# A change to a kernel

A Trainium2 kernel in raw Bass. Each change is traced through the code before it is run; then its result is given, and at the end why.

## The inputs

From the reference program:

~~~python
D_MODEL = 1024
BATCH = 1
SEQ = 256
DEPTH = 2
N_MIXERS = 2
SB_HEADS = 16
SB_HEAD_DIM = D_MODEL // SB_HEADS
SB_BLOCK = 128
RET_HEADS = 4
RET_QK_DIM = D_MODEL // RET_HEADS
RET_V_DIM = 2 * D_MODEL // RET_HEADS
RET_CHUNK = 128
ROPE_BASE = 10000.0
MLP_HIDDEN = 4 * D_MODEL
RMS_EPS = 1e-6
GN_EPS = 1e-6
N_SB_LAYERS = (DEPTH + N_MIXERS - 1) // N_MIXERS
N_RET_LAYERS = DEPTH // N_MIXERS
F32 = jnp.float32
DEPTH_2 = 1
N_META = 16
BLOCK = 128
PAD = BLOCK - N_META
EPS = 1e-6
NEG_INF = -1e30
H_A = 8
DK_A = 128
DV_A = 128
CONV_K = 4
CHUNK = 64
H_B = 8
DH_B = 128
FORGET_BIAS = 2.0
N_KEYS = 128
N_EXPERTS = N_KEYS * N_KEYS
H_P = 8
D_QP = 256
TOPK = 16
PEER_BLOCK = 256
A_QK = H_A * DK_A
A_V = H_A * DV_A
B_W = H_B * DH_B
BRANCH_W = A_V
CONV_CH = 2 * A_QK + A_V
IN_SIZES = (CONV_CH, A_V, H_A, H_A, 3 * B_W, H_B, 2 * D_MODEL)
IN_COLS = 2 * A_QK + 2 * A_V + 2 * H_A + 3 * B_W + H_B + 2 * D_MODEL
_drawn_inputs = setup_inputs
def setup_inputs(seed=0):
    out = dict(first_inputs(seed))
    for name, value in second_inputs(seed + 1).items():
        if name != "x":
            out[name + "_2"] = value
    return out
def setup_inputs(seed=0):
    import zlib
    import numpy as np
    out = dict(_drawn_inputs(seed))
    spreads = {}
    factors = {'norm_mix_2': 4.606,
     'o_norm_a_2': 8.0,
     'q_norm_b_2': 8.0,
     'k_norm_b_2': 8.0,
     'f_bias_2': 4.861,
     'norm_ffn_2': 8.0,
     'peer_wq_2': 4.04,
     'peer_sub_keys_2': 3.98,
     'expert_u_2': 4.446,
     'expert_v_2': 4.003}
    for name, (base, spread) in spreads.items():
        noise = np.random.default_rng([zlib.crc32(name.encode()), seed]).standard_normal(out[name].shape)
        drawn = base * np.exp(spread * noise) if base else spread * noise
        out[name] = jnp.asarray(drawn.astype(out[name].dtype))
    for name, factor in factors.items():
        out[name] = (out[name] * factor).astype(out[name].dtype)
    return out
~~~

## The kernel

This version passes the check below. Parts that the changes do not touch are left out, as marked.

~~~python
from contextlib import ExitStack
import numpy as np
import concourse.bass as bass
from concourse import mybir
F32 = mybir.dt.float32
F32R = mybir.dt.float32r
I32 = mybir.dt.int32
U32 = mybir.dt.uint32
ALU = mybir.AluOpType
ACT = mybir.ActivationFunctionType
AX = mybir.AxisListType.X
P = 128
D = 1024
KD = D // P
S = 256
NT = S // P
META = 16
SM = META + S
# ... lines 19 to 22 left out
HG = 4
# ... lines 24 to 44 left out
TILES = [(0, META), (META, P), (META + P, P)]
AT_ONCE = ("ident", "ones", "from_here", "g_mix0", "g_mix1", "g_mlp0", "g_mlp1", "g_mixer", "g_peer_cols")
# ... lines 47 to 57 left out
def per_partition(v):
    return v.reshape(-1, P).T
def weight_stream(a):
    w_in = a["w_in_2"][0]
    at = np.cumsum([0, CONV_CH, D, H2, H2, CONV_CH, H2, 2 * D])
# ... lines 63 to 78 left out
    where, at = {}, 0
# ... lines 80 to 83 left out
def shape_constants():
    p, f = np.arange(P)[:, None], np.arange(P)[None, :]
    c = {}
    c["ident"] = (p == f)
    c["ones"] = np.ones((P, P))
    c["from_here"] = (p >= f)
    before = (p < f)
# ... lines 91 to 113 left out
def vectors(a):
# ... lines 115 to 124 left out
    rows = {"g_final": a["g_final"], "g_peer": a["norm_ffn_2"][0]}
    v.update({k: np.broadcast_to(x, (P, D)) for k, x in rows.items()})
# ... lines 127 to 130 left out
        self.sem, self.start, self.total = nc.alloc_semaphore(name), {}, 0
# ... lines 132 to 134 left out
    def at(self, stage, k):
        return self.start[stage] + k
class Steps:
    def __init__(self, nc, name):
        self.sem, self.n = nc.alloc_semaphore(name), 0
    def of(self, ins):
        ins.then_inc(self.sem, 1)
        self.n += 1
        return ins
# ... lines 144 to 169 left out
ROW_BUFFER, ROW_TURN, ROW_PRIOR = [], [], []
# ... lines 171 to 184 left out
class Program:
# ... lines 186 to 196 left out
    def place_constants(self, group):
        t = self.place("sb_" + group, [P, self.ins["constants_" + group].shape[1]])
        for name, (rows, at, n) in self.where[group].items():
            self.C[name] = t[0:rows, at:at + n]
        return t
    def memory(self):
        nc = self.nc
        self.top = self.most = (nc.sbuf_base + 63) // 32 * 32
        self.C = {}
        self.psum = nc.alloc_psum_tensor("banks", [P, 8 * BANK], F32)
# ... lines 207 to 283 left out
        at = self.top
        self.d_states = self.place("dS", [P, 2, HG * P])
        self.top = at
        for n in ("dAT", "dA", "dT", "dTT"):
# ... lines 288 to 300 left out
        at = self.top
# ... lines 302 to 305 left out
        at = self.top
# ... lines 307 to 346 left out
    def signals(self):
# ... lines 348 to 363 left out
        self.st, at = {}, 0
# ... lines 365 to 367 left out
        self.freed_v, self.freed_a = s("cols_banks_freed_by_vector"), s("cols_banks_freed_by_scalar")
        self.cols_done_v, self.cols_done_a = s("cols_made_by_vector"), s("cols_made_by_scalar")
        for name, n in COLS:
            if name != "branch_b":
                self.freed_a.plan(name, n // 2 if name in PUT else n)
            if name in PUT or name == "queries":
                self.freed_v.plan(name, n // 2 if name in PUT else n)
            if name in ("mlp_up0", "mlp_up1", "conv", "branch_b"):
                self.cols_done_v.plan(name, n)
            if name in ("mlp_up0", "mlp_up1"):
                self.cols_done_a.plan(name, n)
        self.tile0, self.rows_done = s("rows_tile0_summed"), s("rows_made")
        for name, halves in HALVES.items():
            self.tile0.plan(name, halves)
            self.rows_done.plan(name, halves * NT)
        self.squared_v, self.squared_a = s("squares_summed_by_vector"), s("squares_summed_by_scalar")
        self.rooted = s("roots_made")
        self.diag_v, self.diag_a = s("root_diagonals_by_vector"), s("root_diagonals_by_scalar")
        for name, n in (("sb", NT), ("ret", 1), ("mixer", NT)):
            self.diag_v.plan(name, n)
        self.diag_a.plan("ret", 1)
        self.pieces_scaled = nc.alloc_semaphore("mixer_pieces_scaled")
        self.roots_spread, self.roots_moved = s("rows_of_roots_made"), s("rows_of_roots_moved")
        for signal, other in ((self.roots_spread, "ret"), (self.roots_moved, "mixer")):
            for name in ("sb", other):
                signal.plan(name, 1)
        self.inverse_ready = nc.alloc_semaphore("inverse_squares_ready")
        self.turns_scaled = nc.alloc_semaphore("ret_turns_scaled")
        self.meta_normed = nc.alloc_semaphore("meta_normed")
        self.gained, self.gained_squared = nc.alloc_semaphore("rows_gained"), nc.alloc_semaphore("halves_squared")
        self.mixer_sums, self.final_sums = nc.alloc_semaphore("mixer_sums"), nc.alloc_semaphore("final_sums")
        self.h_normed, self.tokens_ready = nc.alloc_semaphore("h_normed"), nc.alloc_semaphore("tokens_ready")
        for name, n_v, n_a in SQUARES:
            self.squared_v.plan(name, n_v)
            self.squared_a.plan(name, n_a)
        for name, n in ROOTS:
            self.rooted.plan(name, n)
        self.turned, self.turned_hi, self.turned_lo = s("pieces_turned"), s("pieces_hi_made"), s("pieces_lo_made")
        for name, n in TURNED:
            for signal in (self.turned, self.turned_hi, self.turned_lo):
                signal.plan(name, n if name != "mixer" else 4 if signal is self.turned else 1 + n)
        self.sb_put_q, self.sb_put_k = nc.alloc_semaphore("sb_q_put"), nc.alloc_semaphore("sb_k_put")
        (self.sb_log, self.sb_kept, self.sb_capped, self.sb_out_hi) = (
            nc.alloc_semaphore("sb_" + n) for n in ("log_made", "kept", "capped", "out_hi"))
        self.attention = {n: s("attention_" + n) for n in (
            "scores", "moved", "bounded", "exp", "shifted", "differences", "sums", "weights", "values", "outputs")}
        for n, signal in self.attention.items():
            signal.plan("sb", SB_H // 2)
            if n in ("scores", "values"):
                signal.plan("ret", RET_H * (NT if n == "values" else 1))
            if n != "moved":
                signal.plan("fa", H2)
        (self.ret_rotated, self.ret_v_put, self.ret_g_put, self.ret_decayed, self.ret_var, self.ret_root, self.ret_gated) = (nc.alloc_semaphore("ret_" + n) for n in (
            "rotated", "v_put", "gates_put", "decayed", "variance", "root", "gated"))
        (self.small_hi_made, self.small_lo_made, self.small_done, self.lam_exp_b, self.lam_exp_a, self.lam_y, self.lam_soft,
         self.lam_cum, self.lam_eg, self.lam_tail, self.lam_ready, self.tok_turned, self.tok_ready) = (
            nc.alloc_semaphore(n) for n in (
                "small_hi", "small_lo", "small_rows", "lam_exp_b", "lam_exp_a", "lam_y", "lam_soft", "lam_cum", "lam_eg",
                "lam_tail", "lam_ready", "tok_turned", "tok_ready"))
        self.conv_silu = nc.alloc_semaphore("conv_silu")
        self.conv_moved = nc.alloc_semaphore("conv_padded")
        self.rms_sq, self.rms_sums, self.rms_read, self.rms_ready, self.rms_scaled = (
            s(n) for n in ("rms_squares", "rms_sums", "rms_read", "rms_roots", "rms_scaled"))
        for name, squares, n in (("conv", 8, 8), ("outs", 2, 12)):
            self.rms_sq.plan(name, squares)
            for signal in (self.rms_sums, self.rms_read, self.rms_ready, self.rms_scaled):
                signal.plan(name, n)
# ... lines 435 to 441 stand in the diff
            for n, k in names.items():
                self.d[n].plan(group, k)
        self.first_query = len(HALF_BLOCKS) // 2 + 1
        self.half_made, self.fill_moved = nc.alloc_semaphore("halves_made"), nc.alloc_semaphore("half_blocks_moved")
        self.z_gated = nc.alloc_semaphore("z_gated")
        self.fa_turned, self.fa_gain = nc.alloc_semaphore("fa_v_turned"), nc.alloc_semaphore("fa_gain")
        self.fa_v_put = nc.alloc_semaphore("fa_v_cleared_and_put")
        self.branch_hi = nc.alloc_semaphore("branch_hi_made")
        self.branch_lo = nc.alloc_semaphore("branch_lo_made")
        self.y_gated, self.merged = nc.alloc_semaphore("branches_gated"), nc.alloc_semaphore("branches_added")
        self.merged_hi = nc.alloc_semaphore("merged_hi")
        self.v_in = [nc.alloc_semaphore(f"last_v_landed{j}") for j in range(APART)]
        self.first_half = len(HALF_BLOCKS) // 2 + 2
        self.keyed, self.scored = nc.alloc_semaphore("key_products"), nc.alloc_semaphore("key_scores_moved")
        self.uv_in = [nc.alloc_semaphore(f"uv_landed{j}") for j in range(NUV)]
        (self.indexed, self.neg_top, self.gate_exp, self.dots, self.gelu, self.coefs, self.diags, self.added, self.final) = (
            nc.alloc_semaphore(n) for n in ("indices", "neg_top", "gate_exp", "dots", "gelu", "coefs", "diagonals", "rows_added",
                                            "h_final"))
    def attended(self, step, stage, n):
        return self.attention[step].sem, self.attention[step].at(stage, n)
    def bank(self, b, width=BANK):
        return self.psum[:, b * BANK:b * BANK + width]
    def banks(self, first, n, width=BANK):
        return self.psum[:, first * BANK:(first + n) * BANK].rearrange("p (b n) -> p b n", b=n)[:, :, 0:width]
    def sync_blocks(self):
        w, own = self.ins["weights"], N_BLOCKS - AHEAD
        for b in range(own):
            if b == own - 1:
                self.sp.wait_ge(self.rows_done.sem, self.rows_done.at("mix_out", 4))
                self.sync_ahead(own)
                self.sync_ahead(own + 1)
            if b >= SLOTS:
                self.sp.wait_ge(self.lo_made, PARTS * (b - SLOTS + 1))
            self.sp.dma_start(self.raw[b % SLOTS][:, :], w[b]).then_inc(self.block_full[b % SLOTS], 16)
        self.sync_ahead(own + 2)
        self.sync_ahead(own + 3)
    def sync_ahead(self, b):
        j = b - (N_BLOCKS - AHEAD)
        self.sp.dma_start(self.ahead[j][:, :], self.ins["weights"][b]).then_inc(self.ahead_full[j], 16)
    def landing(self, b):
        j = b - (N_BLOCKS - AHEAD)
        if j >= 0:
            return self.ahead[j], (self.ahead_full[j], 16)
        return self.raw[b % SLOTS], (self.block_full[b % SLOTS], 16 * (b // SLOTS + 1))
    def scalar_split(self, b):
        if b >= N_BLOCKS:
            return
        n = BLK // PARTS
        raw, landed = self.landing(b)
        self.act.wait_ge(*landed)
        if b >= SLOTS:
            self.act.wait_ge(self.blocks_read, b - SLOTS + 1)
        for p in range(PARTS):
            f = slice(p * n, (p + 1) * n)
            self.act.activation(self.w_hi[b % SLOTS][:, f], raw[:, f], ACT.Copy).then_inc(self.hi_made, 1)
    def vector_split(self, b, parts=range(PARTS)):
        if b >= N_BLOCKS:
            return
        n = BLK // PARTS
        for p in parts:
            f = slice(p * n, (p + 1) * n)
            self.dve.wait_ge(self.hi_made, PARTS * b + p + 1)
            self.dve.tensor_tensor(self.w_lo[b % SLOTS][:, f], self.landing(b)[0][:, f], self.w_hi[b % SLOTS][:, f],
                                   ALU.subtract).then_inc(self.lo_made, 1)
    def gpsimd_split(self, b, p):
        n = BLK // PARTS
        f = slice(p * n, (p + 1) * n)
# ... lines 509 to 521 left out
    def tensor_cols(self, name, x, width, turned=None, s0=0, s1=None, started=False):
# ... lines 523 to 545 left out
    def tensor_rows(self, name, n_k, x, turned=None, ready=None, between=None):
# ... lines 547 to 605 left out
    def turn_h(self, name, k, t):
        return self.pe.transpose(self.turned_bank(name, k)[:, t * P:(t + 1) * P], self.h[:, t, k * P:(k + 1) * P], self.C["ident"][:, :])
    def scalar_rows(self, name, turned=None, gain=None):
# ... lines 609 to 615 left out
    def vector_rows(self, name, n_k, evac, turned=None, gain=None):
# ... lines 617 to 645 left out
    def scalar_turned(self, name, gain, k0, k1):
        for k in range(k0, k1):
            self.act.wait_ge(self.turned.sem, self.turned.at(name, k + 1))
            self.act.activation(self.x[0][:, k, 0:S], self.turned_bank(name, k), ACT.Copy, scale=gain[:, k:k + 1]).then_inc(self.turned_hi.sem, 1)
# ... lines 650 to 660 left out
    def scalar_put(self, name, dst, width):
        st = self.st[name]
        for s in range(st.n):
            self.act.wait_ge(self.blocks_read, st.first + s + 1)
            self.scalar_split(st.first + s + SLOTS)
            if s % 2 == 1:
                self.act.activation(dst[:, 2 * s:2 * s + 2, :], self.cols_bank(name, s, width), ACT.Copy).then_inc(self.freed_a.sem, 1)
# ... lines 668 to 696 left out
    def vector_diag(self, name, roots):
        self.dve.wait_ge(self.rooted.sem, self.rooted.at(name, 1))
        self.dve.tensor_scalar(self.diag_root[0][:, :], self.C["ident"][:, :], roots[:, 0:1], None, ALU.mult).then_inc(self.diag_v.sem, 1)
    def scalar_diag(self, name, roots):
        self.act.wait_ge(self.rooted.sem, self.rooted.at(name, 2))
        self.act.activation(self.diag_root[1][:, :], self.C["ident"][:, :], ACT.Copy, scale=roots[:, 1:2]).then_inc(self.diag_a.sem, 1)
# ... lines 703 to 705 left out
    def tensor_turn(self, name, rows, pieces):
        for k in range(pieces):
            if k >= 8:
                self.pe.wait_ge(self.turned_lo.sem, self.turned_lo.at(name, k - 7))
            for ap, n, c in rows:
                tr = self.pe.transpose(self.bank(k % 8)[:, c:c + n], ap[:, k * P:(k + 1) * P], self.C["ident"][0:n, 0:n])
# ... lines 712 to 824 left out
    def scalar_stick(self):
# ... lines 826 to 835 left out
        act.activation(self.junk_a[:, 0:S], self.bank(0, S), ACT.Copy, scale=SB_D ** -0.5).then_inc(self.roots_moved.sem, 1)
        qk = self.st["sb_qk"].first
        self.scalar_split(qk + SLOTS)
        for i in range(1, 5):
            c = 2 * (i - 1)
            act.wait_ge(self.blocks_read, qk + 2 * i)
            act.activation(self.sb_qk[:, 8 + c:10 + c, :], self.bank(5).rearrange("p (two n) -> p two n", two=2),
                           ACT.Copy).then_inc(self.sb_put_k, 1)
# ... lines 844 to 863 left out
    def scalar_stick_soft(self, c):
# ... lines 865 to 871 left out
        act.activation(self.sb_z[:, c % 3, :, 0:S], z[:, :, 0:S], ACT.Copy, scale=self.rstd[:, 0:1])
        act.activation(self.sb_z[:, c % 3, :, S:384], z[:, :, S:384], ACT.Copy, scale=self.rstd[:, 1:2]).then_inc(self.attention["moved"].sem, 1)
# ... lines 874 to 880 left out
    def scalar_stick_out(self, c):
        self.act.wait_ge(*self.attended("values", "sb", c + 1))
        self.act.activation(self.sb_o[0][:, c, :], self.bank(2 * (c % 2), S), ACT.Copy).then_inc(self.sb_out_hi, 1)
    def vector_stick(self):
# ... lines 885 to 891 left out
        for t in range(NT):
            dve.tensor_scalar(self.diag_root[t][:, :], self.C["ident"][:, :], self.rstd[:, t:t + 1], None, ALU.mult).then_inc(self.diag_v.sem, 1)
# ... lines 894 to 1070 left out
    def tensor_retention_turn(self, hd):
        pe = self.pe
        pe.wait_ge(self.ret_gated, NT * (hd + 1))
        for i in range(2):
            for j in range(2):
                f = slice((4 * hd + 2 * i + j) * P, (4 * hd + 2 * i + j + 1) * P)
                for t in range(NT):
                    tr = pe.transpose(self.bank(2 + i)[:, j * S + t * P:j * S + (t + 1) * P], self.ret_g[:, t, f], self.C["ident"][:, :])
# ... lines 1079 to 1096 left out
    def scalar_retention(self):
# ... lines 1098 to 1101 left out
        for hd in range(RET_H):
            for gate, dst, func, put in ((0, self.ret_v, ACT.Copy, self.ret_v_put), (1, self.ret_g, ACT.Silu, self.ret_g_put)):
# ... lines 1104 to 1119 left out
    def scalar_retention_turned(self, hd):
        for i in range(2):
            self.act.wait_ge(self.turned.sem, self.turned.at("ret_out", 2 * hd + i + 1))
            self.act.activation(self.ret_o[0][:, 4 * hd + 2 * i:4 * hd + 2 * i + 2, :],
                                self.bank(2 + i).rearrange("p (two n) -> p two n", two=2), ACT.Copy).then_inc(self.turned_hi.sem, 1)
# ... lines 1125 to 1128 left out
        both = self.ret_qk[:, o:o + 4, :].rearrange("p (h two) n -> p h two n", two=2)
# ... lines 1130 to 1229 left out
    def vector_last_rows(self):
# ... lines 1231 to 1261 left out
        for t in range(NT):
            dve.tensor_scalar(self.diag_root[t][:, :], self.C["ident"][:, :], self.mixer_root[:, t:t + 1], None,
                              ALU.mult).then_inc(self.diag_v.sem, 1)
    def scalar_last_rows(self):
# ... lines 1266 to 1269 left out
        act.activation(self.x[0][:, :, 0:META], self.meta_scaled(), ACT.Copy).then_inc(self.turned_hi.sem, 1)
# ... lines 1271 to 1282 left out
        act.activation(self.small[0][:, :, :], self.C["small"].rearrange("p (k n) -> p k n", k=KD), ACT.Copy).then_inc(self.small_hi_made, 1)
# ... lines 1284 to 1295 left out
    def tensor_mixer_pieces(self, pieces):
        for k in pieces:
            for t in range(NT):
                tr = self.pe.transpose(self.mixer_piece(k)[:, t * P:(t + 1) * P], self.hg[:, t, k * P:(k + 1) * P], self.C["ident"][:, :])
        tr.then_inc(self.turned.sem, 1)
    def tensor_mixer_first(self):
# ... lines 1302 to 1304 left out
        for k in range(KD):
            tr = pe.transpose(self.bank(0)[:, k * META:(k + 1) * META], self.meta_rows[:, k * P:(k + 1) * P], self.C["ident"][0:META, 0:META])
# ... lines 1307 to 1322 left out
    def scalar_mixer_norm(self):
        self.act.wait_ge(self.turned.sem, self.turned.at("mixer", 4))
        self.act.activation(self.junk_a[:, 0:S], self.bank(2, S), ACT.Copy).then_inc(self.roots_moved.sem, 1)
        for k in range(KD):
            self.act.wait_ge(self.pieces_scaled, k + 2)
            self.act.activation(self.x[0][:, k, META:SM], self.piece_scaled(k), ACT.Copy).then_inc(self.turned_hi.sem, 1)
# ... lines 1329 to 1359 left out
        at = slice(quarter * QUARTER, quarter * QUARTER + H2)
# ... lines 1361 to 1389 left out
        dve, C, row, step = self.dve, self.C, self.row, self.v_step
# ... lines 1391 to 1424 left out
    def tensor_token_columns(self):
# ... lines 1426 to 1428 left out
        for t, (c, n) in enumerate(TILES):
            for j in range(4):
                o = (4 * t + j) * H2
                tr = pe.transpose(ps[0:n, o:o + H2], self.lam[0:H2, j, c:c + n], self.C["ident"][0:H2, 0:H2])
# ... lines 1433 to 1484 left out
    def scalar_conv(self):
# ... lines 1486 to 1489 left out
        for s in range(st.n):
# ... lines 1491 to 1495 left out
            act.activation(self.conv_in[:, at:at + 2, pad:], self.conv_bank(s), ACT.Copy)
            for sub in range(2):
                j = 2 * s + sub
                moved = act.activation(self.conv_out[:, j, :], self.conv_bank(s)[:, sub, :], ACT.Copy, scale=w[:, j, pad:pad + 1])
# ... lines 1500 to 1548 left out
    def of(self, name, t):
        x = self.d_meta[name][:, :] if t == 0 else self.d_wide[name][:, t - 1, :]
        return x.rearrange("p (h n) -> p h n", h=HG)
    def each(self, constant, n, at=0):
# ... lines 1553 to 1560 left out
    def joined(self, lvl, t, j):
        n = TILES[t][1]
        return self.level_bank(t, j)[:, 0:HG * n // 2].rearrange("p (h b s) -> p h b s", h=HG, s=1 << lvl)
    def whole(self, lvl, t):
        return t > 0 and lvl == self.LEVELS[t] - 1
    def level_count(self, lvl, t):
        return sum(len(self.active(l)) for l in range(1, lvl)) + self.active(lvl).index(t) + 1
# ... lines 1568 to 1590 left out
    def scalar_fill(self, i):
# ... lines 1592 to 1595 left out
        if name == "fa_qkv":
            act.activation(self.fa_qkv[:, c, :], self.bank(FILL_BANK, SM), ACT.Copy).then_inc(self.fill_moved, 1)
        elif name == "delta_z":
            act.activation(self.spent(0)[:, c // HG, c % HG, :], self.bank(FILL_BANK, S), ACT.Silu).then_inc(self.fill_moved, 1)
        else:
            act.activation(self.y[c // KD][:, c % KD, :], self.bank(FILL_BANK, S), ACT.Copy if c // KD else ACT.Sigmoid).then_inc(self.fill_moved, 1)
        if sub:
            self.scalar_split(b + SLOTS)
    def vector_fill(self, i):
        name, s, sub, b = self.fill(i)
        if i and sub == 0:
            self.vector_split(b - 1 + SLOTS)
    def fill_point(self, engine_fill, group, point):
        if (group, point) in FILL_AT:
            engine_fill(FILL_AT[group, point])
    def spent(self, group):
        return self.conv_out[:, :, :].rearrange("p (a g h) n -> p a g h n", a=3, g=2)[:, 0:2, group, :, 0:S]
    def delta_outputs(self):
        return self.conv_out[:, 2 * H2:3 * H2, 0:S]
    def tensor_delta(self, group):
        pe, C, d = self.pe, self.C, self.d
        q, k, v = self.group_qkv(group)
        def wait(name, n):
            pe.wait_ge(d[name].sem, d[name].at(group, n))
        def fill(point):
            self.fill_point(self.tensor_fill, group, point)
        if group == 0:
            pe.wait_ge(self.rows_spread, 16 * 3)
        for j, name in enumerate(("G", "beta", "eG")):
            if j:
                wait("rows_used", j)
            for hh in range(HG):
                h = group * HG + hh
                mm = self.tensor_pick(self.bank(hh, SM), name, h, hh, SM)
            mm.then_inc(d["rows"].sem, 1)
            fill(j)
        wait("rows_used", 3)
        if group == 0:
            pe.wait_ge(self.conv_silu, self.st["conv"].n)
        for t, (c, n) in enumerate(TILES):
            tile = slice(c, c + n)
            kk, qk, kt, vt = (self.bank(b)[0:n, :] for b in range(4))
            if t:
                wait("prod_used", t)
            for hh in range(HG):
                mm = pe.matmul(kk[:, hh * n:(hh + 1) * n], k[:, hh, tile], self.d_kb[:, hh, tile], start=True, stop=True)
                if t:
                    mm = pe.matmul(qk[:, hh * n:(hh + 1) * n], k[:, hh, tile], q[:, hh, tile], start=True, stop=True)
            mm.then_inc(d["prod"].sem, 1)
            if t:
                wait("turn_used", t)
            for hh in range(HG):
                pe.transpose(kt[:, hh * P:(hh + 1) * P], k[:, hh, tile], C["ident"][:, :])
                mm = pe.transpose(vt[:, hh * P:(hh + 1) * P], v[:, hh, tile], C["ident"][:, :])
            mm.then_inc(d["turn"].sem, 1)
            fill(3 + t)
            wait("masked", t + 1)
            back = self.bank(4 + t)[0:n, :]
            for hh in range(HG):
                mm = pe.transpose(back[:, hh * n:(hh + 1) * n], self.of("dAT", t)[:, hh, :], C["ident"][0:n, 0:n])
            mm.then_inc(d["back"].sem, 1)
        fill(6)
        fill(7)
        wait("A", 3)
        for lvl in range(1, 7):
            for t in self.active(lvl):
                n, i, half = TILES[t][1], self.level_count(lvl, t), P // 2
                a, b, tt = self.of("dA", t), self.of("dB", t), self.of("dTT", t)
                turned, ps = self.level_bank(t, 1), self.joined(lvl, t, 0)
                if lvl > 1:
                    wait("T", self.level_count(lvl - 1, t))
                else:
# ... lines 1668 to 1676 stand in the diff
                    if self.whole(lvl, t):
                        mm = pe.matmul(ps[0:half, hh, 0, :], a[half:P, hh, 0:half], tt[half:P, hh, half:P], start=True, stop=True)
                    else:
                        mm = pe.matmul(ps[:, hh], b[:, hh, :], self.second(tt, lvl)[:, hh], start=True, stop=True)
                mm.then_inc(d["M"].sem, 1)
            fill(6 + 2 * lvl)
            for t in self.active(lvl):
                n, i, half = TILES[t][1], self.level_count(lvl, t), P // 2
                m1, tm, pzt = self.of("dM", t), self.of("dT", t), self.joined(lvl, t, 2)
                wait("M1", i)
                for hh in range(HG):
                    if self.whole(lvl, t):
                        mm = pe.matmul(pzt[0:half, hh, 0, :], tm[0:half, hh, 0:half], m1[0:half, hh, 0:half], start=True, stop=True)
                    else:
                        mm = pe.matmul(pzt[:, hh], tm[:, hh, :], m1[:, hh, 0:n // 2].rearrange("p (b s) -> p b s", s=1 << lvl),
                                       start=True, stop=True)
                mm.then_inc(d["Z"].sem, 1)
            fill(7 + 2 * lvl)
        wait("T", 15)
        H = [slice(hh * P, (hh + 1) * P) for hh in range(HG)]
        for t, (c, n) in enumerate(TILES):
            tile, tt = slice(c, c + n), self.of("dTT", t)
            St = self.d_states[:, 1 - t % 2, :]
            right = self.d_bv[0:n, t, :]
            if t:
                ks = self.bank(0)
                wait("state", t)
                for hh in range(HG):
                    mm = pe.matmul(ks[:, H[hh]], k[:, hh, tile], St[:, H[hh]], start=True, stop=True)
                mm.then_inc(d["ks"].sem, 1)
                fill(19 + 2 * t)
                wait("rhs", t)
                right = self.d_rhs[:, :]
            pv = self.bank(1)[0:n, :]
            for hh in range(HG):
                mm = pe.matmul(pv[:, H[hh]], tt[:, hh, :], right[:, H[hh]], start=True, stop=True)
            mm.then_inc(d["pv"].sem, 1)
            fill(20 + 2 * t)
            wait("vn", t + 1)
            if t < 2:
                ps = self.bank(2)
                for hh in range(HG):
                    mm = pe.matmul(ps[:, H[hh]], self.d_ktail[0:n, t, H[hh]], self.d_vn[0:n, H[hh]], start=True, stop=True)
                mm.then_inc(d["sp"].sem, 1)
            if t:
                po, xc = self.bank(3 + t), slice(c - META, c - META + n)
                for hh in range(HG):
                    pe.matmul(po[:, H[hh]], St[:, H[hh]], self.d_qe[:, hh, xc], start=True, stop=False)
                    mm = pe.matmul(po[:, H[hh]], self.d_vn[:, H[hh]], self.d_attn[:, t - 1, H[hh]], start=False, stop=True)
                mm.then_inc(d["po"].sem, 1)
        fill(25)
    def level_bank(self, t, j):
        if t == 0:
            return self.bank(6)[0:META, 2 * HG * META * (j > 0) + HG * META * (j == 2):]
        return self.bank(3 * (t - 1) + j)
    def scalar_delta(self, group):
        act, d = self.act, self.d
        def fill(point):
            self.fill_point(self.scalar_fill, group, point)
        fill(0)
        for c, n in TILES:
            act.wait_ge(d["rows_used"].sem, d["rows_used"].at(group, 1))
            act.activation(self.d_gam[0:n, :, c:c + n], self.d_gam[0:n, :, c:c + n], ACT.Exp).then_inc(d["gam"].sem, 1)
        fill(1)
        fill(2)
        for t, (c, n) in enumerate(TILES):
            act.wait_ge(d["turn"].sem, d["turn"].at(group, t + 1))
            for hh in range(HG):
                h, f = group * HG + hh, slice(hh * P, (hh + 1) * P)
                act.activation(self.d_ktail[0:n, t, f], self.bank(2)[0:n, f], ACT.Copy, scale=self.token_scalar(t, 3, h))
                made = act.activation(self.d_bv[0:n, t, f], self.bank(3)[0:n, f], ACT.Copy, scale=self.token_scalar(t, 0, h))
            made.then_inc(d["turn_used"].sem, 1)
            fill(3 + t)
            act.wait_ge(d["back"].sem, d["back"].at(group, t + 1))
            act.activation(self.of("dA", t), self.bank(4 + t)[0:n, 0:HG * n].rearrange("p (h n) -> p h n", h=HG),
                           ACT.Copy).then_inc(d["A"].sem, 1)
        fill(6)
        fill(7)
        for lvl in range(1, 7):
# ... lines 1756 to 1766 stand in the diff
        for t, (c, n) in enumerate(TILES):
            if t:
                fill(19 + 2 * t)
            act.wait_ge(d["pv"].sem, d["pv"].at(group, t + 1))
            if t == 2:
                act.wait_ge(d["po"].sem, d["po"].at(group, 1))
            act.activation(self.d_vn[0:n, :], self.bank(1)[0:n, :], ACT.Copy).then_inc(d["vn"].sem, 1)
            fill(20 + 2 * t)
        fill(25)
    def vector_delta(self, group):
        dve, d, step = self.dve, self.d, self.v_step
        q, k, v = self.group_qkv(group)
        last = self.d_last
        def wait(name, n):
            dve.wait_ge(d[name].sem, d[name].at(group, n))
        def fill(point):
            self.fill_point(self.vector_fill, group, point)
        rows = self.banks(0, HG, SM)
        wait("rows", 1)
        for t, (c, n) in enumerate(TILES):
            for hh in range(HG):
                g = dve.tensor_scalar(self.d_gam[0:n, hh, c:c + n], self.bank(hh)[0:n, c:c + n],
                                      self.token_scalar(t, 1, group * HG + hh), 0.0, ALU.subtract, ALU.min)
                if (t, hh) != (2, HG - 1):
                    step.of(g)
        g.then_inc(d["rows_used"].sem, 1)
        if group == 0:
            for i in CONV_FILLS:
                self.vector_fill(i)
        fill(0)
        wait("rows", 2)
        dve.tensor_tensor(self.d_kb[:, :, :], k, rows, ALU.mult).then_inc(d["rows_used"].sem, 1)
        fill(1)
        wait("rows", 3)
        for t, (c, n) in enumerate(TILES):
            step.of(dve.tensor_copy(last[:, :, t:t + 1], rows[:, :, c + n - 1:c + n]))
        dve.tensor_tensor(self.d_qe[:, :, :], q[:, :, META:SM], rows[:, :, META:SM], ALU.mult).then_inc(d["rows_used"].sem, 1)
        fill(2)
        dve.wait_ge(step.sem, step.n)
        for t, (c, n) in enumerate(TILES):
            tile = slice(c, c + n)
            kk, qk = (self.bank(b)[0:n, :] for b in range(2))
            at = self.of("dAT", t)
            wait("prod", t + 1)
            wait("gam", t + 1)
            first = dve.tensor_tensor(at, kk[:, 0:HG * n].rearrange("p (h n) -> p h n", h=HG), self.d_gam[0:n, :, tile], ALU.mult)
            if t == 0:
                first.then_inc(d["prod_used"].sem, 1)
                wait("prod_used", 1)
            else:
                step.of(first)
                dve.wait_ge(step.sem, step.n)
            dve.tensor_tensor(at, at, self.each("earlier", n), ALU.mult).then_inc(d["masked"].sem, 1)
            if t:
                x = self.d_attn[:, t - 1, :].rearrange("p (h n) -> p h n", h=HG)
                dve.tensor_tensor(x, qk[:, :].rearrange("p (h n) -> p h n", h=HG), self.d_gam[0:n, :, tile],
                                  ALU.mult).then_inc(d["prod_used"].sem, 1)
                wait("prod_used", t + 1)
                dve.tensor_tensor(x, x, self.each("not_later", P), ALU.mult).then_inc(d["attn"].sem, 1)
            fill(3 + t)
            wait("masked", t + 1)
            step.of(dve.tensor_tensor(self.of("dTT", t), at, self.each("next", n), ALU.mult))
            dve.wait_ge(step.sem, step.n)
            dve.tensor_tensor(self.of("dTT", t), self.each("ident", n), self.of("dTT", t), ALU.subtract).then_inc(d["T0"].sem, 1)
        fill(6)
        fill(7)
        for lvl in range(1, 7):
            fill(6 + 2 * lvl)
            for t in self.active(lvl):
                i = self.level_count(lvl, t)
                tt, pzt = self.second(self.of("dTT", t), lvl), self.joined(lvl, t, 2)
                if self.whole(lvl, t):
                    tt, pzt = (x[0:P // 2] for x in (tt, pzt))
                wait("Z", i)
                wait(*(("T", self.level_count(lvl - 1, t)) if lvl > 1 else ("T0", t + 1)))
                dve.tensor_tensor(tt, tt, pzt, ALU.subtract).then_inc(d["T"].sem, 1)
            fill(7 + 2 * lvl)
        H = [slice(hh * P, (hh + 1) * P) for hh in range(HG)]
        for t, (c, n) in enumerate(TILES):
            St, new = self.d_states[:, 1 - t % 2, :], self.d_states[:, t % 2, :]
            if t:
                ks = self.bank(0)
                wait("ks", t)
                wait("turn_used", 3)
                for hh in range(HG):
                    x = dve.scalar_tensor_tensor(self.d_rhs[:, H[hh]], ks[:, H[hh]], self.token_scalar(t, 2, group * HG + hh),
                                                 self.d_bv[:, t, H[hh]], ALU.mult, ALU.add)
                x.then_inc(d["rhs"].sem, 1)
                fill(19 + 2 * t)
            ps = self.bank(2)
            if t == 0:
                wait("sp", 1)
                dve.tensor_copy(new, ps).then_inc(d["state"].sem, 1)
                fill(20)
                continue
            if t == 1:
                wait("sp", 2)
                wait("state", 1)
                for hh in range(HG):
                    x = dve.scalar_tensor_tensor(new[:, H[hh]], St[:, H[hh]], last[:, hh, t:t + 1], ps[:, H[hh]], ALU.mult, ALU.add)
                x.then_inc(d["state"].sem, 1)
            po, xc = self.bank(3 + t), slice(c - META, c - META + n)
            fill(20 + 2 * t)
            wait("po", t)
            dve.tensor_copy(self.delta_outputs()[:, group * HG:(group + 1) * HG, xc],
                            po[:, :].rearrange("p (h n) -> p h n", h=HG)).then_inc(d["out"].sem, 1)
        fill(25)
    def gpsimd_delta(self, group):
        pool, d, step = self.pool, self.d, self.g_step
        def wait(name, n):
            pool.wait_ge(d[name].sem, d[name].at(group, n))
        wait("prod_used", 3)
        for lvl in range(1, 7):
            for t in self.active(lvl):
                if self.whole(lvl, t):
# ... lines 1882 to 1888 stand in the diff
    OUT_FILLS = {1: 41, 3: 42, 5: 43, 7: 44, 9: 45, 10: 46, 11: 47}
    def out_squares(self, c):
        i, hd = c // 4, 2 * (c % 4)
        if i == 2:
            return self.spent(1)[:, hd // HG, hd % HG:hd % HG + 2, :], S
        return self.fa_sq[:, i, hd:hd + 2, :], SM
    def tensor_outs(self):
        pe, C = self.pe, self.C
        v = self.fa_qkv[:, 2 * H2:3 * H2, :]
        j = 0
        pe.wait_ge(self.fill_moved, 24)
        pe.wait_ge(self.d["out"].sem, self.d["out"].at(1, 2))
        for t, (c, n) in enumerate(TILES):
            for half in range(2):
                ps = self.bank(j)[0:n, :]
                for hh in range(4):
                    tr = pe.transpose(ps[:, hh * P:(hh + 1) * P], v[:, 4 * half + hh, c:c + n], C["ident"][:, :])
                tr.then_inc(self.fa_turned, 1)
                j += 1
        self.tensor_fill(BETWEEN_FILLS[0])
        pe.wait_ge(self.fa_v_put, 1 + 6)
        for c in range(12):
            pe.wait_ge(self.rms_sq.sem, self.rms_sq.at("outs", 1 if c < 4 else 2))
            if c >= 3:
                pe.wait_ge(self.rms_read.sem, self.rms_read.at("outs", c - 2))
            self.tensor_sums(self.out_squares(c)[0], c, self.out_squares(c)[1])
            if c in self.OUT_FILLS:
                self.tensor_fill(self.OUT_FILLS[c])
    def scalar_outs(self):
        act, out = self.act, self.delta_outputs()
        act.wait_ge(self.d["out"].sem, self.d["out"].at(1, 2))
        act.activation(self.spent(1), out.rearrange("p (a h) n -> p a h n", a=2), ACT.Square)
        self.scalar_fill(BETWEEN_FILLS[0])
        act.wait_ge(self.rms_sq.sem, self.rms_sq.at("outs", 1))
        act.activation(self.fa_sq[:, 1], self.fa_qkv[:, H2:2 * H2, :], ACT.Square).then_inc(self.rms_sq.sem, 1)
        act.preload_act_table_set(LN_EXP)
        for c in range(12):
            squares, width = self.out_squares(c)
            self.scalar_roots("outs", squares, c, width, 1.0 / DH)
            if c > 8:
                self.scalar_branch_hi(c - 9)
            if c in self.OUT_FILLS:
                self.scalar_fill(self.OUT_FILLS[c])
        self.scalar_branch_hi(3)
    def scalar_branch_hi(self, c):
        heads = slice(2 * c, 2 * c + 2)
        self.act.wait_ge(self.rms_scaled.sem, self.rms_scaled.at("outs", 8 + c + 1))
        self.act.activation(self.branch[0][0][:, heads, :], self.delta_outputs()[:, heads, :], ACT.Copy).then_inc(self.branch_hi, 1)
    def vector_branch_lo(self, c):
        heads = slice(2 * c, 2 * c + 2)
        self.dve.wait_ge(self.branch_hi, c + 1)
        self.dve.tensor_tensor(self.branch[0][1][:, heads, :], self.delta_outputs()[:, heads, :], self.branch[0][0][:, heads, :],
                               ALU.subtract).then_inc(self.branch_lo, 1)
    def vector_outs(self):
        dve, C, ws = self.dve, self.C, self.stat[:, 0:1]
        out, z = self.delta_outputs(), self.spent(0)
        dve.tensor_scalar(ws, C["q_norm"][:, 0:1], DH ** -0.5, None, ALU.mult).then_inc(self.fa_gain, 1)
        q = self.fa_qkv[:, 0:H2, :]
        dve.wait_ge(self.d["out"].sem, self.d["out"].at(1, 2))
        dve.tensor_tensor(self.fa_sq[:, 0], q, q, ALU.mult).then_inc(self.rms_sq.sem, 1)
        j = 0
        for t, (c, n) in enumerate(TILES):
            for half in range(2):
                dve.wait_ge(self.fa_turned, j + 1)
                if t == 0:
                    dve.wait_ge(self.fa_v_put, 1 + j)
                dve.tensor_copy(self.fa_v[0:n, t, half * 512:half * 512 + 512], self.bank(j)[0:n, :]).then_inc(self.fa_v_put, 1)
# ... lines 1956 to 1981 left out
    def tensor_forgetting(self):
        pe, C = self.pe, self.C
        q, k = self.fa_qkv[:, 0:H2, :], self.fa_qkv[:, H2:2 * H2, :]
        for i in range(H2 + 2):
# ... lines 1986 to 2014 left out
            if 0 <= h < H2:
# ... lines 2016 to 2018 left out
                for t in range(NT):
                    for j in range(t + 2):
                        c, n = TILES[j]
                        tr = pe.transpose(self.bank(4 + t)[0:n, j * P:(j + 1) * P], self.fa_x[:, h % 2, t, c:c + n], C["ident"][:, :])
# ... lines 2023 to 2036 left out
    def scalar_forgetting(self):
        act, fs = self.act, self.fa_stat
        for i in range(H2 + 3):
# ... lines 2040 to 2046 left out
            if h >= 0:
                act.wait_ge(*self.attended("outputs", "fa", h + 1))
                act.activation(self.branch[1][0][:, h, 0:S], self.spent(1)[:, h // HG, h % HG, :], ACT.Copy).then_inc(self.branch_hi, 1)
            h = i - 1
            if 0 <= h < H2:
# ... lines 2052 to 2054 left out
                for t in range(NT):
                    ps = self.bank(4 + t)
                    act.activation(self.fa_p[0:META, 2 * t, :], ps[0:META, 0:P], ACT.Copy)
                    p = act.activation(self.fa_p[:, 2 * t + 1:3 * t + 2, :], ps[:, P:(t + 2) * P].rearrange("p (a b) -> p a b", b=P), ACT.Copy)
# ... lines 2059 to 2062 left out
        dve, C, step, fs = self.dve, self.C, self.v_step, self.fa_stat
# ... lines 2064 to 2111 left out
    def scalar_merge(self):
        act, st = self.act, self.st["branch_b"]
        act.activation(self.y[1][:, :, :], self.y[1][:, :, :], ACT.Sigmoid).then_inc(self.gates_b, 1)
        for s in range(st.n):
# ... lines 2116 to 2119 left out
            act.activation(self.branch[0][0][:, 2 * s:2 * s + 2, :], self.y[0][:, 2 * s:2 * s + 2, :], ACT.Copy).then_inc(self.merged_hi, 1)
# ... lines 2121 to 2199 left out
    def tensor_row(self, n):
# ... lines 2201 to 2208 left out
        for half in range(2):
            f = slice(D + half * BANK, D + (half + 1) * BANK)
            mm = pe.matmul(self.bank(2 * t + half), self.diag[:, k, :], self.uv[ROW_BUFFER[n]][:, f],
                           start=(u < NT and k == 0), stop=(u >= UNITS - NT and k == TOPK - 1), skip_group_check=True)
            if n == UNITS * TOPK - 1 and half == 0:
# ... lines 2214 to 2217 left out
    def scalar_experts(self):
        act, st = self.act, self.st["queries"]
        self.scalar_squares("peer", self.tokens[:, 1, :])
        def scored(s):
            act.wait_ge(self.keyed, s + 2)
            for t in range(NT):
                act.wait_ge(self.rooted.sem, self.rooted.at("peer", t + 1))
                act.activation(self.scores[:, t, s * 2 * KEYS:(s + 1) * 2 * KEYS], self.bank(SCORE_BANK[s])[:, t * 2 * KEYS:(t + 1) * 2 * KEYS],
                               ACT.Copy, scale=self.rstd[:, t:t + 1]).then_inc(self.scored, 1)
        def first_scored(j, t):
            act.wait_ge(self.keyed, j + 1)
            act.wait_ge(self.rooted.sem, self.rooted.at("peer", t + 1))
            act.activation(self.scores[:, t, j * KEYS:(j + 1) * KEYS], self.bank(SCORE_BANK[j])[:, t * KEYS:(t + 1) * KEYS], ACT.Copy,
                           scale=self.rstd[:, t:t + 1]).then_inc(self.scored, 1)
        for s in range(st.n):
# ... lines 2233 to 2235 left out
            act.activation(self.queries[:, s % 2, 1, :], self.query_bank(s, 1), ACT.Copy).then_inc(self.freed_a.sem, 1)
# ... lines 2237 to 2259 left out
    def scalar_group(self, u, g, k0, k1):
# ... lines 2261 to 2264 left out
        for k in range(k0, k1):
# ... lines 2266 to 2268 left out
            act.activation(self.diag[:, k, :], self.C["ident"][:, :], ACT.Copy, scale=self.coef[:, u, k:k + 1]).then_inc(self.diags, 1)
# ... lines 2270 to 2315 left out
    def vector_sum(self, t):
        for half in range(2):
            f = slice(half * BANK, (half + 1) * BANK)
            if t == NT - 1 and half == 0:
# ... lines 2320 to 2322 left out
            self.dve.tensor_tensor(self.h[:, t, f], self.h[:, t, f], self.bank(2 * t + half), ALU.add).then_inc(self.final, 1)
    CHOICE = ("halves", "pairs", "index")
    def vector_choose(self, u, part):
# ... lines 2326 to 2356 left out
        if u == UNITS - 1:
            two = self.half_twice
            then(dve.tensor_scalar(two[:, :, :], self.half_index[:, :, TOPK - APART:TOPK], 2.0, None, ALU.mult))
            for half in range(2):
                if half:
                    then(dve.tensor_scalar(two[:, 1, :], two[:, 1, :], 1.0, None, ALU.add))
                then(dve.scalar_tensor_tensor(self.index_apart[:, half, :], two[:, 0, :], float(KEYS), two[:, 1, :], ALU.mult, ALU.add))
# ... lines 2364 to 2373 left out
    def vector_dots(self, u, k0, k1):
        dve, t = self.dve, u % NT
        for k in range(k0, k1):
            n = u * TOPK + k
            rows = self.uv[ROW_BUFFER[n]][:, 0:D]
            dve.wait_ge(self.uv_in[ROW_BUFFER[n]], 16 * ROW_TURN[n])
            dve.tensor_tensor_reduce(rows, rows, self.tokens[:, t, :], 1.0, 0.0, ALU.mult, ALU.add,
# ... lines 2381 to 2390 left out
    def gpsimd_experts(self):
# ... lines 2392 to 2410 left out
        for half in range(2):
            for j in range(APART):
                n = UNITS * TOPK - APART + j
                if half == 0:
                    pool.wait_ge(self.added, ROW_PRIOR[n] + 1)
                pool.indirect_dma_start(self.uv[ROW_BUFFER[n]][:, half * D:(half + 1) * D], None, halves,
                                        bass.IndirectOffsetOnAxis(ap=self.index_apart[:, half, j:j + 1], axis=0)).then_inc(
                                            self.v_in[j] if half else self.uv_in[ROW_BUFFER[n]], 16)
    def sync_program(self):
# ... lines 2420 to 2422 left out
        rows = self.out.rearrange("o (t p) d -> t p (o d)", p=P)
        for t in range(NT):
            for half in range(2):
                f = slice(half * BANK, (half + 1) * BANK)
                sp.wait_ge(self.final, 2 * t + half + 1)
                sp.dma_start(rows[t][:, f], self.h[:, t, f]).then_inc(self.stored, 16)
# ... lines 2429 to 2439 left out
        for group in range(2):
# ... lines 2441 to 2460 left out
        for group in range(2):
# ... lines 2462 to 2483 left out
        for group in range(2):
# ... lines 2485 to 2498 left out
        for group in range(2):
# ... lines 2500 to 2519 left out
    for group, names in groups.items():
# ... lines 2521 to 2533 left out
~~~

## The check

Each version is built for the chip and then run in the instruction-level simulator with its race detector on. The run must end, and the outputs must be finite and agree with the reference within bounds. A version can fail by a data race, a semaphore race, a deadlock, NaN or inf, wrong values, a read of memory that it has not written, or a refusal by the build. The simulator fills memory that was never written with NaN and refuses most reads of bytes that still belong to an earlier tile.

## Change 1, to the kernel above

~~~diff
--- before.py
+++ after.py
@@ -435,7 +435,7 @@
         self.gates_b = nc.alloc_semaphore("second_gates")
         self.rows_spread = nc.alloc_semaphore("rows_spread")
         names = {"rows": 3, "rows_used": 3, "gam": 3, "prod": 3, "prod_used": 3, "turn": 3, "turn_used": 3, "masked": 3, "attn": 2,
-                 "back": 3, "A": 3, "T0": 3, "B": 13, "M": 15, "M1": 15, "Z": 15, "T": 15, "ks": 2,
+                 "back": 3, "A": 3, "T0": 3, "B": 13, "M": 30, "M1": 15, "Z": 15, "T": 15, "ks": 2,
                  "rhs": 2, "pv": 3, "vn": 3, "sp": 2, "po": 2, "state": 2, "out": 2}
         self.d = {n: s("d_" + n) for n in names}
         for group in range(2):
@@ -1668,9 +1668,10 @@
                     wait("T0", t + 1)
                 for hh in range(HG):
                     if self.whole(lvl, t):
-                        pe.transpose(turned[0:half, hh * half:(hh + 1) * half], tt[0:half, hh, 0:half], C["ident"][0:half, 0:half])
+                        mm = pe.transpose(turned[0:half, hh * half:(hh + 1) * half], tt[0:half, hh, 0:half], C["ident"][0:half, 0:half])
                     else:
-                        pe.transpose(turned[:, hh * n:(hh + 1) * n], tt[:, hh, :], C["ident"][0:n, 0:n])
+                        mm = pe.transpose(turned[:, hh * n:(hh + 1) * n], tt[:, hh, :], C["ident"][0:n, 0:n])
+                mm.then_inc(d["M"].sem, 1)
                 if not self.whole(lvl, t):
                     wait("B", i)
                 for hh in range(HG):
@@ -1756,11 +1757,12 @@
             for t in self.active(lvl):
                 n, i, whole = TILES[t][1], self.level_count(lvl, t), self.whole(lvl, t)
                 rows, cols = (P // 2, P // 2) if whole else (n, n)
-                act.wait_ge(d["M"].sem, d["M"].at(group, i))
+                act.wait_ge(d["M"].sem, d["M"].at(group, 2 * i - 1))
+                act.activation(self.of("dT", t)[0:rows, :, 0:cols],
+                               self.level_bank(t, 1)[0:rows, 0:HG * cols].rearrange("p (h n) -> p h n", h=HG), ACT.Copy)
+                act.wait_ge(d["M"].sem, d["M"].at(group, 2 * i))
                 act.activation(self.of("dM", t)[0:rows, :, 0:n // 2],
-                               self.level_bank(t, 0)[0:rows, 0:HG * n // 2].rearrange("p (h n) -> p h n", h=HG), ACT.Copy)
-                act.activation(self.of("dT", t)[0:rows, :, 0:cols],
-                               self.level_bank(t, 1)[0:rows, 0:HG * cols].rearrange("p (h n) -> p h n", h=HG),
+                               self.level_bank(t, 0)[0:rows, 0:HG * n // 2].rearrange("p (h n) -> p h n", h=HG),
                                ACT.Copy).then_inc(d["M1"].sem, 1)
             fill(6 + 2 * lvl)
             fill(7 + 2 * lvl)
@@ -1882,7 +1884,7 @@
                     continue
                 n = TILES[t][1]
                 if lvl > 1:
-                    wait("M", self.level_count(lvl - 1, t))
+                    wait("M", 2 * self.level_count(lvl - 1, t))
                 else:
                     wait("A", t + 1)
                 pool.tensor_tensor(self.of("dB", t), self.of("dA", t), self.each("merge", n, lvl * P), ALU.mult).then_inc(d["B"].sem, 1)
~~~

### Trace

1. The diff in order.
 - `names`: the plan of `d["M"]` per group goes from 15 to 30.
 - `tensor_delta`: the last of the HG transposes into `turned` (`level_bank(t, 1)`) now does `then_inc(d["M"].sem, 1)`, before `wait("B", i)` and the matmuls into `ps` (`level_bank(t, 0)`), which keep their own increment.
 - `scalar_delta`: the `d_T` copy out of `level_bank(t, 1)` moves first, behind `M` at `2 * i - 1`. The `dM` copy out of `level_bank(t, 0)` comes second, behind `2 * i`, and carries the `M1` increment.
 - `gpsimd_delta`: the wait before rewriting `dB` becomes `2 * self.level_count(lvl - 1, t)`.

2. Does the count of 30 fit? Constants `B` 13 and `M` 15 agree with t=0 active at levels 1 to 3 (META=16) and t=1, 2 active at levels 1 to 6: 3 + 6 + 6 = 15. `B` skips the two whole cases at level 6, giving 13. PE now increments twice per pair, 30 per group, so group 1 starts right after group 0. The count closes.

3. Do the values name the right events? `level_count` is i = 1, 2, 3 at level 1, 4, 5, 6 at level 2, and 15 at the last. PE visits pairs in that same order: transposes of i raise the count to 2i-1, matmuls to 2i. For i=1 these are 1 and 2; for i=7 they are 13 and 14; for i=15 they are 29 and 30. All increments come from PE matmul-class instructions, and the Trainium skill's TensorE page says matmuls start and complete in program order. So no other increment can meet the wait for 2i-1. No semaphore race here.

4. GpSimd: for lvl=2, t=0 it waits on 2*1 = 2, the end of the matmuls that read `dB` at level 1. For lvl=6 with t=1 or 2, `whole` skips. For lvl=4, t=1, `level_count(3, 1)` = 8, so 16, the matmuls of that pair. `dB` is not rewritten under a PE read. Closed.

5. Can the new order form a cycle? PE's transposes of i wait on `T` of the previous level, or `T0`. ACT waits on 2i-1, which beyond the earlier pairs needs those transposes, then on 2i, which needs `B` i except in the two whole cases. `B` i needs earlier `M` counts, or `A`. `M1` follows, then `Z`, then `T`. Every arrow points forward in i and level; no cycle in the printed lines.

6. Is `dT` overwritten while still read? Readers of `dT` are the Z matmuls of the previous level, `tm[:, hh, :]`. They precede the transposes of the next level on PE and complete first. ACT's write waits for 2i-1 and so for them. Likewise `dM` at 2i. Closed by PE order.

7. Does `M1` still cover both copies? The `dT` copy is now without an increment of its own, followed by the `dM` copy with one. ScalarE is a strict FIFO; PE's Z waits on `M1`, raised when the second copy finishes. The FIFO holds queue order, and the earlier copy must finish by then; the two copies touch disjoint tiles. The read of bank 1 or 4 is likewise finished before `T`, which precedes the next overwrite.

8. Operands: a Copy activation from PSUM to SBUF is legal, and the shapes are the old ones. For a whole level, `rows, cols` = 64, 64, and the transposes write `turned[0:half, ...]` over 4*64 = 256 columns; the copy reads the same 256. All were written before 2i-1.

9. Which PSUM banks are in use between the two counts? After 2i-1, ACT may read `level_bank(t, 1)` while PE goes on with `wait("B", i)` and matmuls into `level_bank(t, 0)`. Do these share a bank? For t=1, `self.bank(3 * (t - 1) + j)` gives bank 1 for the read and bank 0 for the write. For t=2, bank 4 for the read and bank 3 for the write. Separate.

10. For t=0: `return self.bank(6)[0:META, 2 * HG * META * (j > 0) + HG * META * (j == 2):]`. j=0 starts at column 0, j=1 at column 2*4*16 = 128, j=2 at 192. All three lie in bank 6, partitions 0 to 15, one quadrant. The M product takes HG*n//2 = 32 columns from 0; the turned block takes columns 128 to 191. The addresses are disjoint but the bank and the quadrant are the same.

11. Does anything keep ACT's read and PE's write apart for t=0? At level 1, i=1: PE raises `M` to 1, then needs only `B` at 1. `B` 1 comes from GpSimd after `A` 1 and `prod_used` 3; neither `B` nor those waits depend on ACT's `dT` copy. ACT leaves `wait_ge(..., 1)` and reads bank 6, columns 128 to 191, while PE issues four matmuls into bank 6, columns 0 to 31. At level 2, i=4: `B` 4 waits on `M` 2, again long past. At level 3, i=7: the same. Nothing orders the pair in either direction. PE's first wait on ACT after this is `wait("M1", i)`, in the Z loop, after those matmuls.

12. Did the previous order cover it? There ACT waited for the count after the matmuls, so both reads of bank 6 came after PE's last write, and Z's writes came after `M1`. The early increment removes precisely that. The PSUM page of the Trainium skill says that a TensorE write and a ScalarE access in one bank and quadrant at once is a collision whichever columns are touched, with bad read data possible.

13. Later on bank 6: Z for t=0 waits on `M1`, and DVE reads after `Z`. These stay ordered. `back` for t=2 uses bank 6, ended by `wait("A", 3)`. No further conflict.

14. Weighing: counts, ordering of `dB`, `dT`, `dM` and progress hold. For t=0 at levels 1 to 3 in both groups, ScalarE's read of bank 6 and TensorE's write of bank 6 are unordered, and the time between the two releases is short. The forecast is a PSUM bank conflict, first met at level 1 of group 0. Values would be right in a run that ignored bank conflicts.

Verdict before the run: it fails with a data race (chance of passing: 8 in 100).

### Result

The version failed with a data race.

~~~text
PsumBankConflict: PSUM bank conflict (core 0): Activation READ(banks) and the earlier PE WRITE(banks) both use PSUM bank 6, partitions 0-31, and nothing orders them: the earlier instruction is PE instruction #5081 and engine Activation is only synchronized with PE instructions through #5077.
Prior Instruction I-6045 :  PE Matmult out=[dt.float32@banks_set+3096:[[4096, 16], [1, 8]]] in=[dt.float32@dTTm_124_set+50:[[64, 16], [4, 4], [1, 2]], dt.float32@dBm_112_set+48:[[64, 16], [1, 16]]] start_tensor_calc=True stop_tensor_calc=True tile_size=(32, 32) tile_position=(0, 0)  update:S[d_M]++1
Current Instruction I-10650 : ACT Activation wait:S[d_M]>=1 out=[dt.float32@dTm_122_set:[[64, 16], [1, 64]]] in=[dt.float32@banks_set+3200:[[4096, 16], [1, 64]], 0, 1, 0] func=ActivationFunctionType.Copy 
~~~

## Trying a fix

Step 11 found it. PE #5081 is the fourth matmul after #5077, whose increment satisfies `S[d_M]>=1`; it writes from 3096 while Activation reads from 3200, both in bank 6. Tile `t == 0` needs the count after its matmuls; tiles 1 and 2 can keep the early one.

~~~diff
--- before.py
+++ after.py
@@ -1758,5 +1758,5 @@
                 n, i, whole = TILES[t][1], self.level_count(lvl, t), self.whole(lvl, t)
                 rows, cols = (P // 2, P // 2) if whole else (n, n)
-                act.wait_ge(d["M"].sem, d["M"].at(group, 2 * i - 1))
+                act.wait_ge(d["M"].sem, d["M"].at(group, 2 * i - (t > 0)))
                 act.activation(self.of("dT", t)[0:rows, :, 0:cols],
                                self.level_bank(t, 1)[0:rows, 0:HG * cols].rearrange("p (h n) -> p h n", h=HG), ACT.Copy)
~~~

For `t == 0` both ScalarE reads of bank 6 now follow PE's matmuls, and the Z writes still wait for `M1`. Tiles 1 and 2 keep `2 * i - 1`, with banks 0 and 1 or 3 and 4 apart. Every counted increment remains and no cycle arises, since `B` needs no ScalarE copy of its own level. The remaining risk is an early `d_T` write on the wide tiles meeting an access in lines left out, which seems small. Chance of passing: 93 in 100.

The patched version passed the check.

The pass bears out step 11: with bank 6 ordered for `t == 0`, no second fault showed. The patched version was not run on a chip. The patch cures the fault and gives up only the early `dT` copy of that tile; tiles 1 and 2 keep theirs. A bank of its own for that turned block would be another place to mend, but the printed lines show none free. No run tested the change's hunks singly.

## Why change 1 failed

The deciding rule is the one on the PSUM page of the Trainium skill: two different engines must be kept apart by bank and quadrant, not by address. The check enforces it. Before the change both ScalarE copies waited for the count after the matmuls into `ps`, and PE's Z writes waited for `M1`, so for t=0 the accesses to the shared bank took turns.

A chip run (not run) could be harmed: the PSUM page reports `PSUM_COLLISION` and wrong read data when such accesses overlap.

The trace in hindsight. Steps 10 to 12 decide the case, and they hold: step 10 gives the bank layout, step 11 the missing order and step 12 what the old wait had covered. The recount holds as well: 15 pairs give 30 counts, t=0 has i = 1, 4, 7, and the `dB` waits are 2 and 16 in the two trips tried.

Step 11 calls `wait("M1", i)` PE's first later wait on ACT, but `fill(6 + 2 * lvl)` stands before the Z loop and the body of `tensor_fill` is left out, so that is not shown. It comes after the matmuls and changes nothing.

Step 12 ends too broadly. Of the old order only one part was lost, that the `dT` read follows the matmuls; the `dM` read still waits for `2 * i`, and the Z writes still wait for `M1`. The added increment does not lose it by itself either: the patched version keeps the increment for t=0 and changes only the count that ScalarE awaits.

Step 7's statement that the earlier ACT copy must have finished rests on FIFO order. The patched version keeps that arrangement and meets no objection in the simulator, which settles nothing for a chip. The activity lists and `LEVELS` are left out, so step 2 inferred them from 13 and 15.

To carry over. When an earlier count lets one engine access a PSUM block while another engine may still access a second one, compute bank and quadrant of both blocks for every tile, the small one included, since disjoint columns do not separate them.
